# A change to a kernel

A Trainium2 kernel in raw Bass. Each change is traced through the code before it is run; then its result is given, and at the end why.

## The inputs

From the reference program:

~~~python
D_MODEL = 1024
BATCH = 1
SEQ = 256
DEPTH = 2
A_HEADS = 16
A_KV_HEADS = 4
A_HEAD_DIM = 64
A_REP = A_HEADS // A_KV_HEADS
IDX_HEADS = 8
IDX_DIM = 64
IDX_TOPK_MAX = 256
Q_BLOCK = 128
A_Q = A_HEADS * A_HEAD_DIM
A_KV = A_KV_HEADS * A_HEAD_DIM
A_IN = A_Q + 2 * A_KV + IDX_HEADS * IDX_DIM + IDX_DIM + IDX_HEADS
A_SPLITS = (A_Q, A_Q + A_KV, A_Q + 2 * A_KV, A_Q + 2 * A_KV + IDX_HEADS * IDX_DIM,
            A_Q + 2 * A_KV + IDX_HEADS * IDX_DIM + IDX_DIM)
B_HEADS = 4
B_DK = D_MODEL // 2 // B_HEADS
B_DV = D_MODEL // B_HEADS
B_GATE_RANK = 16
B_GATE_TAU = 16.0
B_CHUNK = 64
B_QK = B_HEADS * B_DK
B_V = B_HEADS * B_DV
B_IN = 2 * B_QK + 2 * B_V + B_GATE_RANK
B_SPLITS = (B_QK, 2 * B_QK, 2 * B_QK + B_V, 2 * B_QK + 2 * B_V)
D_FF = 4 * D_MODEL
ROPE_THETA = 500000.0
ROT_DIM = A_HEAD_DIM // 4
LN_EPS = 1e-5
RMS_EPS = 1e-6
DN_ALPHA = (2 * DEPTH) ** 0.25
DN_BETA = (8 * DEPTH) ** -0.25
N_A_LAYERS = (DEPTH + 1) // 2
N_B_LAYERS = DEPTH // 2
DEPTH_2 = 1
def setup_inputs(seed=0):
    out = dict(first_inputs(seed))
    for name, value in second_inputs(seed + 1).items():
        if name != "x":
            out[name + "_2"] = value
    return out
def setup_inputs(seed=0):
    import zlib
    import numpy as np
    out = dict(_drawn_inputs(seed))
    spreads = {}
    factors = {'b_b_a': 4.426,
     'b_g_norm': 8.0,
     'b_fgt_2': 32.856,
     'lam_q1_2': 4.431,
     'lam_k1_2': 3.186,
     'lam_k2_2': 2.822,
     'diff_norm_2': 2.768,
     'b_glu_2': 7.302,
     'conv_dw_b_2': 3.971,
     'conv_ln_g_2': 2.797,
     'conv_ln_b_2': 8.0,
     'b_gate_2': 8.0,
     'ffn_dw_b_2': 3.892}
    for name, (base, spread) in spreads.items():
        noise = np.random.default_rng([zlib.crc32(name.encode()), seed]).standard_normal(out[name].shape)
        drawn = base * np.exp(spread * noise) if base else spread * noise
        out[name] = __import__('jax').numpy.asarray(drawn.astype(out[name].dtype))
    for name, factor in factors.items():
        out[name] = (out[name] * factor).astype(out[name].dtype)
    return out
~~~

## The kernel

This version passes the check below. Parts that the changes do not touch are left out, as marked.

~~~python
import numpy as np
import concourse.bass as bass
from concourse import mybir
from concourse.alu_op_type import AluOpType as ALU
from contextlib import ExitStack
P = 128
S = 256
D = 1024
DB = D // P
RING = 4
# ... lines 11 to 16 stand in the diff
ALPHA = 4 ** 0.25
CONV_K = 31
CPAD = CONV_K - 1
FB = 22
VECTORS = [("ln_mix_g", 16), ("ln_mix_b", 16), ("ln_mlp_g", 16), ("ln_mlp_b", 16), ("b_b_a", 4), ("b_g_norm", 2),
           ("norm_mix_pre_2", 8), ("norm_mix_post_2", 8), ("norm_x_pre_2", 8), ("norm_x_post_2", 8),
           ("norm_mem_2", 8), ("norm_ffn_pre_2", 8), ("norm_ffn_post_2", 8), ("diff_norm_2", 1), ("b_glu_2", 8),
           ("conv_dw_b_2", 4), ("conv_ln_g_2", 4), ("conv_ln_b_2", 4), ("b_gate_2", 32), ("ffn_dw_b_2", 44),
           ("conv_dw_2", 4 * CONV_K), ("sc_w_2", 12), ("ffn_dw_2", 3 * 44)]
COL = {}
for _name, _n in VECTORS:
    COL[_name] = sum(n for m, n in VECTORS[:len(COL)])
NV = sum(n for _, n in VECTORS)
# ... lines 30 to 39 left out
U0 = {}
NU = 0
for _name, _n in UNITS:
    U0[_name] = NU
    NU += _n
GLA_FILL = {1: ("gr", 0), 3: ("gr", 1)}
def plan():
    job, last, n = {}, {}, [0]
    def add(name, i=0, unit=None, banks=1):
        job[name, i] = n[0]
        n[0] += banks
        if unit:
            last[U0[unit] + i] = n[0] - 1
    def units(name, count, banks=1):
        for i in range(count):
            add(name, i, name, banks)
    def norm(name, mean=False):
# ... lines 57 to 69 stand in the diff
    units("ao", 4); norm("ln0", True)
    for layer in range(2):
        for half in range(2):
            units(f"up{layer}{half}", 8); units(f"dn{layer}{half}", 8)
        norm(f"ln{2 * layer + 1}", True)
        if layer == 0:
            units("gq", 2); units("gk", 2); add("alow"); add("gate_a", 0); add("gate_a", 1)
            units("gv", 4)
# ... lines 78 to 105 left out
JOB, LAST = plan()
CONSTS = [("ident", P), ("ones", S), ("causal", S), ("chunk", S), ("perm", P), ("level", 7 * 64), ("scan", S),
          ("inv", 1), ("rot", 1), ("norot", 1), ("ln_eps", 1), ("rms_eps", 1), ("one", 1), ("zero", 1)]
CC = {}
for _name, _n in CONSTS:
    CC[_name] = sum(n for m, n in CONSTS[:len(CC)])
NC = sum(n for _, n in CONSTS)
def shape_constants():
# ... lines 114 to 136 left out
    inv = np.float32(500000.0) ** (-np.arange(0, 16, 2, dtype=np.float32) / np.float32(16))
# ... lines 138 to 144 left out
def build(nc, units_d, x_d, mem_d, pos_d, vec_d, const_d, narrow_a_d, narrow_b_d, narrow_f_d, w_a2_d, b_fgt_d, lam_d, out_d):
    f32, f32r = mybir.dt.float32, mybir.dt.float32r
    i32 = mybir.dt.int32
    ACT, AX = mybir.ActivationFunctionType, mybir.AxisListType
    ctx = ExitStack()
    with ctx:
        def sem(name):
            return ctx.enter_context(nc.semaphore(name))
        def sbuf(name, shape, dt=f32, where=ctx):
            return where.enter_context(nc.sbuf_tensor(name, shape, dt))
        raw = [sbuf(f"raw{i}", [P, UW]) for i in range(RING)]
        whi = [sbuf(f"whi{i}", [P, UW], f32r) for i in range(RING)]
        wlo = [sbuf(f"wlo{i}", [P, UW], f32r) for i in range(RING)]
# ... lines 158 to 161 left out
        consts = sbuf("consts", [P, NC])
        vec = sbuf("vec", [P, NV])
        hvec = sbuf("hvec", [P, 32 + 8 + 1])
        zsum = sbuf("zsum", [P, S])
        dev = sbuf("dev", [P, 8])
        inv = sbuf("inv", [P, 8])
# ... lines 168 to 170 left out
        def vcol(name, i=0):
            return vec[:, COL[name] + i:COL[name] + i + 1]
        ident, ones = const("ident"), const("ones", 0, P)
# ... lines 174 to 176 left out
        nmax = sbuf("nmax", [P, 2, 2])
        rsum = sbuf("rsum", [P, 2, 2])
        rinv = sbuf("rinv", [P, 2])
        squares_of = pr + lg
# ... lines 181 to 191 stand in the diff
        rbuf = [rbuf0, rbuf1]
        fh, fl, relu0, relu1, sqr0, sqr1 = stage(
            ("fh", [P, 16, S], f32r), ("fl", [P, 16, S], f32r), ("relu0", [P, 2, S]), ("relu1", [P, 2, S]),
            ("sqr0", [P, 2, S]), ("sqr1", [P, 2, S]))
        relu, sqr = [relu0, relu1], [sqr0, sqr1]
        narrow_b, w_a2, alow, gqT, gkT, gv_tok, rgate, gtmp, bcum, decay, qk, attnT, state1, state2 = stage(
            ("narrow_b", [P, DB, 16]), ("w_a2", [16, 512]), ("alow", [16, S]), ("gqT", [P, 4, S]), ("gkT", [P, 4, S]),
# ... lines 199 to 212 left out
        memT, xkT, xv_tok, xqT = stage(
            ("memT", [P, DB, S]), ("xkT", [P, 4, S]), ("xv_tok", [P, 2, 512]), ("xqT", [P, 4, S]))
        gh, gl, fpad0, fpad1, fconv, fth, fy = stage(
            ("gh", [P, FB, S], f32r), ("gl", [P, FB, S], f32r), ("fpad0", [P, 2, 2 + S]), ("fpad1", [P, 2, 2 + S]),
            ("fconv", [P, 2, 2, S]), ("fth", [P, 2, S]), ("fy", [P, 2, S]))
        fpad = [fpad0, fpad1]
        lin = [ctx.enter_context(nc.psum_tensor(f"lin{i}", [P, 2, S], f32)) for i in range(RING)]
        att = [ctx.enter_context(nc.psum_tensor(f"att{i}", [P, 512], f32)) for i in range(4)]
        raw_full = [sem(f"raw_full{i}") for i in range(RING)]
        hi_ready = sem("hi_ready")
        lo_ready = sem("lo_ready")
# ... lines 224 to 229 stand in the diff
        reduced, trig = sem("reduced"), sem("trig")
        roped, kswapped = sem("roped"), sem("kswapped")
        idx_acc = sem("idx_acc")
        lg_ready, neg_ready, exp_done, p_ready = sem("lg_ready"), sem("neg_ready"), sem("exp_done"), sem("p_ready")
        pT_psum, pT_sb, pv_psum, o_done = sem("pT_psum"), sem("pT_sb"), sem("pv_psum"), sem("o_done")
        a_exp, a_pT_psum, a_pT_sb, a_pv_psum, a_done = sem("a_exp"), sem("a_pT_psum"), sem("a_pT_sb"), sem("a_pv_psum"), sem("a_done")
        z_summed, centered, squared, normed = sem("z_summed"), sem("centered"), sem("squared"), sem("normed")
        paired, scaled, inv_ready = sem("paired"), sem("scaled"), sem("inv_ready")
        sqr_done, fhi, flo = sem("sqr_done"), sem("fhi"), sem("flo")
        softplus = sem("softplus")
        gr_tanh, lvl_arg, lvl_exp, lvl_qk, attn_acc = sem("gr_tanh"), sem("lvl_arg"), sem("lvl_exp"), sem("lvl_qk"), sem("attn_acc")
        state_psum, state_ready = sem("state_psum"), sem("state_ready")
        kd_ready, q_decayed, gla_squared, gla_y = sem("kd_ready"), sem("q_decayed"), sem("gla_squared"), sem("gla_y")
        fg_soft, fc_ready = sem("fg_soft"), sem("fc_ready")
# ... lines 244 to 250 stand in the diff
            for name, k in events:
                out[name] = n
                n += k
            return out
# ... lines 255 to 262 left out
        PAIRED = counts([(e, len(p)) for e, p in PAIRS.items()])
        INV = counts([(e, 1) for e in ("ln0", "ln1", "gla", "ln2", "ln3", "pre_mix", "ya", "conv", "mem", "post_mix", "pre_x",
                                       "post_x", "pre_ffn", "post_ffn")])
        SUMMED = {"ln0": 0, "ln1": 8, "ln2": 16, "ln3": 24}
        def per(n, g, step):
            return n if g is None else n + g * step
        def low_ready(eng, u, g=None):
            eng.wait_ge(lo_ready, per(u + 1, g, RING))
        def evacuated(eng, j, g=None):
            eng.wait_ge(evac[j % RING], per(j // RING + 1, g, 1))
        def filled(eng, j, g=None):
            eng.wait_ge(job_done, per(j + 1, g, RING))
        class Chain:
            def __init__(self, eng, s):
                self.eng, self.sem, self.n, self.g, self.step = eng, s, 0, None, 0
            def link(self, ins):
                ins.then_inc(self.sem, 1)
                self.n += 1
                self.eng.wait_ge(self.sem, per(self.n, self.g, self.step))
# ... lines 282 to 308 left out
        block = ctx.enter_context(nc.Block())
        @block.sync
        def _(sp):
            def load(u):
                if u >= RING:
                    low_ready(sp, u - RING)
                sp.dma_start(raw[u % RING][:], units_d[u]).then_inc(raw_full[u % RING], 16)
            load(0)
            sp.dma_start(h[:], x_d).then_inc(x_loaded, 16)
            for u in range(1, RING):
                load(u)
            for u in range(RING, NU):
                load(u)
            for c in range(4):
# ... lines 323 to 328 stand in the diff
            def bank(j, g=None):
                if j >= RING:
                    evacuated(pe, j - RING, g)
                return lin[j % RING]
            def three(out, w, a, first, last):
                mm(out, w[0], a[0], start=first, stop=False)
                mm(out, w[0], a[1], start=False, stop=False)
                return mm(out, w[1], a[0], start=False, stop=last)
            def tile(u, i, n=1):
                return (whi[u % RING][:, i * P:(i + n) * P], wlo[u % RING][:, i * P:(i + n) * P])
            def arrived(u, g=None):
                low_ready(pe, u, g)
            def unit_up(u, j, g=None):
                arrived(u, g)
                o = bank(j, g)
                for m in range(2):
                    for k in range(DB):
                        last = three(o[:, m, :], tile(u, m * DB + k), (xh[:, k, :], xl[:, k, :]), k == 0, k == DB - 1)
                last.then_inc(job_done, 1)
# ... lines 348 to 364 left out
            def unit_tok(u, j):
                arrived(u)
                o = bank(j)
                for t in range(2):
                    for k in range(DB):
                        at = slice(t * P, (t + 1) * P)
                        last = three(o[:, t, :], (xh[:, k, at], xl[:, k, at]), tile(u, 2 * k, 2), k == 0, k == DB - 1)
                last.then_inc(job_done, 1)
# ... lines 373 to 380 left out
            def ups(name, event=None):
                for i in range(COUNT[name]):
                    if event and i == 0:
                        unit_first(U0[name], JOB[name, 0], event)
                    else:
                        unit_up(U0[name] + i, JOB[name, i])
            def have(event, n=4):
                pe.wait_ge(split_lo, SPLIT[event] + n)
            def keep_warm(n):
                for _ in range(n):
                    mm(att[0][:, 0:P], ident, ident, start=True, stop=True)
# ... lines 392 to 422 left out
            def layer_norm(name):
                keep_warm(5)
                pe.wait_ge(z_summed, SUMMED[name] + DB)
                mm(bank(JOB[name + "_mean", 0])[:, 0, :], ones, zsum[:], start=True, stop=True).then_inc(job_done, 1)
# ... lines 427 to 472 left out
            def pair_scores(p):
                pe.wait_ge(roped, 5 + p // 2)
# ... lines 475 to 494 left out
            def pair_values(p):
# ... lines 496 to 498 left out
                o = att[2 + p % 2]
                for b in range(2):
                    q0, n = b * P, 2 - b
                    for at, w in ((0, v_tok[:, b, 64 * (p // 2):64 * (p // 2) + 64]), (S, ones[:, 0:64])):
                        for e in range(2):
# ... lines 504 to 520 stand in the diff
                    evacuated(pe, j)
# ... lines 522 to 535 stand in the diff
                for n, hd in enumerate(heads):
# ... lines 537 to 549 stand in the diff
                if s < 8:
                    pair_scores(s)
                if 2 <= s:
                    pair_values(s - 2)
# ... lines 554 to 556 left out
            keep_warm(9)
            ups("ao", "ao")
# ... lines 559 to 756 left out
            banks = [bank(JOB["xo", 0] + b) for b in range(2)]
# ... lines 758 to 786 left out
        def _(act):
# ... lines 788 to 790 left out
            def two(t, c):
                return t[:, 2 * c:2 * c + 2, :]
            def high_part(u, g=None, used=None):
                if u >= NU:
                    return
                act.wait_ge(raw_full[u % RING], per(16 * (u // RING + 1), g, 16))
                if u >= RING:
                    act.wait_ge(job_done, per(LAST[u - RING] + 1 if used is None else used, g, RING))
                f(whi[u % RING][:], raw[u % RING][:], ACT.Copy).then_inc(hi_ready, 1)
# ... lines 800 to 805 left out
            def copy(name, i, dst, scale=1.0):
                unit(name, i)
                j = JOB[name, i]
                f(dst, lin[j % RING][:], ACT.Copy, scale=scale).then_inc(evac[j % RING], 1)
            def split(event, src, ready, n=4):
                for c in range(n):
                    ready(c)
                    f(two(xh, c), two(src, c), ACT.Copy).then_inc(split_hi, 1)
# ... lines 814 to 822 left out
            def deviation(name, over, eps, n=2):
# ... lines 824 to 829 left out
                f(dev[:, 0:n], sums, ACT.Sqrt, scale=1.0 / over, bias=eps).then_inc(evac[j % RING], 1)
# ... lines 831 to 854 left out
            def att_transposed(u):
# ... lines 856 to 859 left out
                f(pT[u % 2][:, 0:n, :], att[2][:, 0:n * P].rearrange("p (n q) -> p n q", q=P), ACT.Copy).then_inc(pT_sb, 1)
            def att_result(u):
                act.wait_ge(pv_psum, u + 1)
                n = 1 if UNITS_ATT[u][0] == "D" else 2
                f(att_out(u), att[3][att_rows(u), 0:n * P], ACT.Copy).then_inc(o_done, 1)
            def att_step(s, u0, n):
                if 2 <= s < n + 2:
                    att_transposed(u0 + s - 2)
                if s < n:
# ... lines 869 to 902 stand in the diff
                    evacuated(act, j + e)
                    sc = scores[2 * (p % 2) + e]
                    for m in range(2):
                        w = P * (m + 1)
                        last = f(sc[:, m, 0:w], sc[:, m, 0:w], ACT.Exp, scale=-1.0, bias=amax[:, 2 * (p % 2) + e, m:m + 1])
                    last.then_inc(a_exp, 1)
            def pair_transposed(p):
                for e in range(2):
                    act.wait_ge(a_pT_psum, 2 * p + e + 1)
                    if p >= 2 and e == 0:
                        act.wait_ge(a_pv_psum, p - 1)
                    f(apT[2 * (p % 2) + e][:, 0:3, :], att[e][:, 0:3 * P].rearrange("p (n q) -> p n q", q=P), ACT.Copy).then_inc(a_pT_sb, 1)
# ... lines 915 to 920 stand in the diff
            passed("ao")
            layer_norm("ln0", "mlp0", lambda m: vcol("ln_mix_b", m))
            def mlp(layer):
                for half in range(2):
                    up, dn = f"up{layer}{half}", f"dn{layer}{half}"
                    base = 8 * (2 * layer + half)
                    with act.Fori(0, 2) as g:
                        for i in range(RING):
# ... lines 929 to 931 left out
                            f(relu[i % 2][:], lin[j % RING][:], ACT.Relu).then_inc(evac[j % RING], 1)
                            act.wait_ge(sqr_done, per(base + i + 1, g, RING))
                            f(fh[:, bass.ds(g * 8 + 2 * i, 2), :], sqr[i % 2][:], ACT.Copy).then_inc(fhi, 1)
# ... lines 935 to 947 left out
            f(alow[:], lin[j % RING][0:16, 0, :], ACT.Copy).then_inc(evac[j % RING], 1)
# ... lines 949 to 952 left out
            f(decay[:], decay[:], ACT.Ln, bias=one).then_inc(softplus, 1)
            def gla_fill(name, i):
                unit(name, i)
                f(two(rgate, i), lin[JOB[name, i] % RING][:], ACT.Tanh, scale=0.5).then_inc(gr_tanh, 1)
            def level_decay(l):
                act.wait_ge(lvl_arg, l + 1)
                f(decay[:], gtmp[:], ACT.Exp, scale=1.0 / 16).then_inc(lvl_exp, 1)
# ... lines 960 to 969 left out
            f(decay[:], bcum[:], ACT.Exp, scale=1.0 / 16).then_inc(lvl_exp, 1)
            f(gtmp[:], gtmp[:], ACT.Exp, scale=-1.0 / 16).then_inc(lvl_exp, 1)
# ... lines 972 to 974 left out
            for t in range(2):
                j = JOB["kd", t]
                filled(act, j)
                f(kd_tok[:, t, :], lin[j % RING][:].rearrange("p a s -> p (a s)"), ACT.Copy).then_inc(evac[j % RING], 1)
            for t in range(2):
                for i in range(2):
                    j = JOB["gla_o", 2 * t + i]
                    filled(act, j)
                    f(qk[:, 4 * i:4 * i + 4, t * P:(t + 1) * P], lin[j % RING][:].rearrange("p a (b s) -> p (a b) s", s=P), ACT.Copy).then_inc(evac[j % RING], 1)
# ... lines 984 to 998 left out
            act.dma_start(lamv[:], lam_d.partition_broadcast(P)).then_inc(mix_loaded, 16)
# ... lines 1000 to 1083 left out
            for i in range(2):
# ... lines 1085 to 1087 left out
                f(mtmp[i][:], two(conv, i), ACT.Tanh, scale=0.5).then_inc(conv_tanh, 1)
# ... lines 1089 to 1121 left out
            for c in range(4):
                j = JOB["xo", 0] + c
                filled(act, j)
                f(two(z, c), lin[j % RING][:], ACT.Copy).then_inc(evac[j % RING], 1)
# ... lines 1126 to 1129 left out
            deviation("pre_ffn", D, eps_rms)
            split("ffn", z, is_scaled("pre_ffn"))
            for s in range(FB + 2):
                if s < FB:
# ... lines 1134 to 1147 stand in the diff
                    act.wait_ge(ff_y, u + 1)
                    f(gh[:, u, :], fy[:, u % 2, :], ACT.Copy).then_inc(ff_hi, 1)
            for i in range(COUNT["fd"]):
                high_part(U0["fd"] + i + AHEAD)
            squares("post_ffn", z, lambda c: evacuated(act, JOB["fd", 2 * c + 1]))
            deviation("post_ffn", D, eps_rms)
        @block.vector
        def _(dve):
# ... lines 1156 to 1158 left out
            def two(t, c):
                return t[:, 2 * c:2 * c + 2, :]
            def over(row, n=2):
                return row[:, None, :].broadcast_to([P, n, S])
            def psum(j, g=None):
                filled(dve, j, g)
                return lin[j % RING]
            def read_out(ins, j):
                ins.then_inc(evac[j % RING], 1)
            def low_part(u, g=None):
                if u < NU:
                    dve.wait_ge(hi_ready, per(u + 1, g, RING))
                    v.tensor_tensor(wlo[u % RING][:], raw[u % RING][:], whi[u % RING][:].bitcast(f32), ALU.subtract).then_inc(lo_ready, 1)
            def next_low(name, i=None):
                for n in range(COUNT[name]) if i is None else (i,):
                    low_part(U0[name] + n + AHEAD)
            def low(event, src, c):
                dve.wait_ge(split_hi, SPLIT[event] + c + 1)
                v.tensor_tensor(two(xl, c), two(src, c), two(xh, c).bitcast(f32), ALU.subtract).then_inc(split_lo, 1)
            def inverse(name, n=2):
# ... lines 1179 to 1183 left out
                v.reciprocal(inv[:, 0:n], dev[:, 0:n]).then_inc(inv_ready, 1)
            def center(name, t, width, n=4):
                j = JOB[name + "_mean", 0]
                p = psum(j)
                for c in range(n):
                    ins = v.scalar_tensor_tensor(out=two(t, c), in0=over(p[:, 0, :]), scalar=-1.0 / width, in1=two(t, c), op0=ALU.mult, op1=ALU.add)
# ... lines 1190 to 1196 left out
            def scale(name, c, src, dst, g_name, i=0):
                j = JOB[name + "_rstd", 0]
                p = psum(j)
                for m in (2 * c, 2 * c + 1):
                    ins = v.scalar_tensor_tensor(out=dst[:, m, :], in0=src[:, m, :], scalar=vcol(g_name, i + m), in1=p[:, 0, :], op0=ALU.mult, op1=ALU.mult)
# ... lines 1202 to 1205 left out
            def layer_norm(name, layer, event, g_name, b_name):
                def bias(m):
                    return vcol(b_name, DB * layer + m)
                def low_biased(c):
                    dve.wait_ge(split_hi, SPLIT[event] + c + 1)
                    for m in (2 * c, 2 * c + 1):
                        ins = v.scalar_tensor_tensor(out=xl[:, m, :], in0=z[:, m, :], scalar=bias(m), in1=xh[:, m, :].bitcast(f32), op0=ALU.add, op1=ALU.subtract)
# ... lines 1213 to 1237 left out
            def rms_residual(name, g_name):
# ... lines 1239 to 1241 left out
                for c in range(4):
                    for m in (2 * c, 2 * c + 1):
                        ins = v.scalar_tensor_tensor(out=z[:, m, :], in0=z[:, m, :], scalar=vcol(g_name, m), in1=p[:, 0, :], op0=ALU.mult, op1=ALU.mult)
# ... lines 1245 to 1251 left out
            def add_up(m, n, g=None):
                v.tensor_tensor(zsum[:, None, :], zsum[:, None, :], z[:, m, :] if g is not None else z[:, m:m + 1, :], ALU.add).then_inc(z_summed, 1)
                dve.wait_ge(z_summed, per(n, g, RING))
# ... lines 1255 to 1276 left out
            def att_scale(u):
# ... lines 1278 to 1282 left out
                if UNITS_ATT[u][0] == "D":
                    link(v.tensor_tensor(rinv[:, 1:2], rinv[:, 1:2], lamt[:, 4:5], ALU.mult))
                    link(v.tensor_scalar(p1, p1, rinv[:, 1:2], None, ALU.mult))
                    last = v.scalar_tensor_tensor(out=p0, in0=p0, scalar=rinv[:, 0:1], in1=p1, op0=ALU.mult, op1=ALU.subtract)
# ... lines 1287 to 1289 left out
                last.then_inc(p_ready, 1)
            def att_step(s, u0, n):
                if s < n:
                    att_neg(u0 + s)
# ... lines 1294 to 1310 stand in the diff
                link(v.scalar_tensor_tensor(out=dst[:], in0=turns[:], scalar=-6.28125, in1=ang[:], op0=ALU.mult, op1=ALU.add))
# ... lines 1312 to 1324 stand in the diff
                p = psum(j)
                read_out(v.tensor_tensor(rtmp[:, 0:n, :], p[:, 0:n, :], over(sinT, n), ALU.mult), j)
                link(v.tensor_tensor(dst, dst, over(cosT, n), ALU.mult))
# ... lines 1328 to 1343 stand in the diff
                w = P * (t + 1)
                for n, hd in enumerate(heads):
                    first = i in (0, 2) and n == 0
                    ins = v.scalar_tensor_tensor(out=work[:, t, 0:w], in0=rbuf[i % 2][:, n * w:(n + 1) * w], scalar=iw[:, t, hd:hd + 1],
                                                 in1=const("causal", P * (1 - t), S) if first else work[:, t, 0:w], op0=ALU.mult, op1=ALU.add)
                    if n < len(heads) - 1:
# ... lines 1350 to 1356 stand in the diff
                    link(v.max(top8[:], work[:, t, 0:w]))
# ... lines 1358 to 1365 stand in the diff
                    filled(dve, j + e)
                    if p >= 2:
                        dve.wait_ge(a_pT_psum, 2 * (p - 2) + e + 1)
                    for m in range(2):
                        w = P * (m + 1)
                        last = v.tensor_tensor_reduce(out=scores[2 * (p % 2) + e][:, m, 0:w], in0=lin[(j + e) % RING][:, m, 0:w], in1=selbias[:, m, 0:w],
                                                      scale=-64 ** -0.5, scalar=3.0e38, op0=ALU.add, op1=ALU.min, accum_out=amax[:, 2 * (p % 2) + e, m:m + 1])
                    read_out(last, j + e)
            def pair_result(p):
                dve.wait_ge(a_pv_psum, p + 1)
                if p:
                    dve.wait_ge(a_done, p)
                o = att[2 + p % 2]
                link(v.reciprocal(asum[:], o[:, S:2 * S]))
                v.tensor_tensor(qT[:, p, :], o[:, 0:S], asum[:], ALU.mult).then_inc(a_done, 1)
# ... lines 1381 to 1390 stand in the diff
                low("ao", qT, c)
            residual("ao", "ln0")
            layer_norm("ln0", 0, "mlp0", "ln_mix_g", "ln_mix_b")
            def mlp(layer):
                for half in range(2):
                    up, dn = f"up{layer}{half}", f"dn{layer}{half}"
                    base = 8 * (2 * layer + half)
                    with dve.Fori(0, 2) as g:
                        for i in range(RING):
# ... lines 1400 to 1402 left out
                            dve.wait_ge(fhi, per(base + i + 1, g, RING))
                            at = bass.ds(g * 8 + 2 * i, 2)
                            v.tensor_tensor(fl[:, at, :], sqr[i % 2][:], fh[:, at, :].bitcast(f32), ALU.subtract).then_inc(flo, 1)
                    with dve.Fori(0, 2) as g:
                        for i in range(RING):
# ... lines 1408 to 1411 left out
                            if half == 0:
                                ins = v.scalar_tensor_tensor(out=z[:, m, :], in0=h[:, m, :], scalar=ALPHA, in1=p[:, 0:1, :], op0=ALU.mult, op1=ALU.add)
                            else:
                                ins = v.tensor_tensor(z[:, m, :], z[:, m, :], p[:, 0:1, :], ALU.add)
# ... lines 1416 to 1440 left out
            def level_args(l):
# ... lines 1442 to 1447 left out
                v.tensor_tensor(out[:, :, 1, :], b[:, :, 1, :], r, ALU.subtract).then_inc(lvl_arg, 1)
            def level_pairs(l):
# ... lines 1450 to 1453 left out
                for side, src in ((0, gkT), (1, gqT)):
                    part = [t.rearrange("p a (n two w) -> p (a n) two w", two=2, w=half)[:, :, side, :] for t in (qk[:, 4 * (l % 2):4 * (l % 2) + 4, :], src[:], decay[:])]
                    ins = v.tensor_tensor(part[0], part[1], part[2], ALU.mult)
# ... lines 1457 to 1511 left out
            for c in (1, 2):
                for i in range(2):
# ... lines 1514 to 1516 left out
                    for n in range(2):
                        hd = 2 * i + n
                        ins = v.scalar_tensor_tensor(out=state[c][:, hd, :], in0=state[c - 1][:, hd, :], scalar=decay[:, hd, c * 64 + 63:c * 64 + 64],
                                                     in1=att[2 * c - 2 + i][:, n * S:(n + 1) * S], op0=ALU.mult, op1=ALU.add)
                    ins.then_inc(state_ready, 1)
            def gated(hd):
                evacuated(dve, JOB["gla_o", hd // 2])
                evacuated(dve, JOB["gla_o", 2 + hd // 2])
                for dv in range(2):
                    m = 2 * hd + dv
                    ins = v.scalar_tensor_tensor(out=rgate[:, m, :], in0=rgate[:, m, :], scalar=vcol("b_g_norm", dv), in1=qk[:, m, :], op0=ALU.mult, op1=ALU.mult)
# ... lines 1528 to 1536 left out
            for hd in range(4):
                j = JOB["gla_rstd", hd // 2]
                p = psum(j)
                if hd % 2:
                    ins = v.scalar_tensor_tensor(out=two(qk, hd), in0=two(rgate, hd), scalar=0.5, in1=over(p[:, 1, :]), op0=ALU.mult, op1=ALU.mult)
                    read_out(ins, j)
                else:
                    ins = v.scalar_tensor_tensor(out=two(qk, hd), in0=two(rgate, hd), scalar=0.5, in1=over(p[:, 0, :]), op0=ALU.mult, op1=ALU.mult)
# ... lines 1545 to 1571 left out
            def conv_taps(n0, n1):
                for n in range(n0, min(n1, 4 * CONV_K)):
# ... lines 1574 to 1577 left out
                    else:
                        ins = v.scalar_tensor_tensor(out=conv[:, b, :], in0=x, scalar=w, in1=conv[:, b, :], op0=ALU.mult, op1=ALU.add)
# ... lines 1580 to 1583 left out
            def short_conv(i):
                evacuated(dve, JOB["s", 3 * i + 2])
                evacuated(dve, JOB["s", 3 * i + 1])
                for m in range(2):
                    b = 2 * i + m
                    acc = mtmp[1][:, m, :]
# ... lines 1590 to 1597 left out
            def branch_sum(n, b, i, event=None):
                for c in (2 * i, 2 * i + 1):
# ... lines 1600 to 1605 left out
                    else:
                        ins = v.scalar_tensor_tensor(out=two(z, c), in0=t[:], scalar=0.5, in1=two(z, c), op0=ALU.mult, op1=ALU.add)
# ... lines 1608 to 1612 left out
            for s in range(10):
                next_low(*(("c", s) if s < 4 else ("s", s - 4)))
                if s < 4 and s % 2:
# ... lines 1616 to 1619 left out
                    for m in range(2):
                        b = s - 1 + m
                        ins = v.scalar_tensor_tensor(out=upad[:, b, CPAD:], in0=p[:, m, :], scalar=vcol("b_glu_2", b), in1=mtmp[0][:, m, :], op0=ALU.add, op1=ALU.mult)
# ... lines 1623 to 1638 left out
            for i in range(1, 4):
# ... lines 1640 to 1643 left out
                elif i == 3:
                    for c in range(2):
                        j = JOB["ya_rstd", c]
                        p = psum(j)
                        for n in range(2):
                            hd = 2 * c + n
                            ins = v.scalar_tensor_tensor(out=aqT[:, hd, :], in0=aqT[:, hd, :], scalar=hvec[:, 40:41], in1=p[:, n, :], op0=ALU.mult, op1=ALU.mult)
# ... lines 1651 to 1679 left out
            for b in range(4):
                ins = v.scalar_tensor_tensor(out=conv[:, b, :], in0=conv[:, b, :], scalar=vcol("conv_ln_g_2", b), in1=p[:, 0, :], op0=ALU.mult, op1=ALU.mult)
# ... lines 1682 to 1726 left out
            for c in range(2):
                low("xo", xqT, c)
            next_low("xo")
            rms_residual("post_x", "norm_x_post_2")
            for i in range(2):
                link(v.memset(fpad[i][:, :, 0:2], 0.0))
            rms("pre_ffn", h, z, "norm_ffn_pre_2", "ffn")
            for s in range(FB + 2):
# ... lines 1735 to 1744 stand in the diff
                            link(ins)
                    ins.then_inc(ff_conv, 1)
                if 1 <= s < FB + 1:
                    u = s - 1
                    dve.wait_ge(ff_tanh, u + 1)
                    if u >= 2:
                        dve.wait_ge(ff_lo, u - 1)
                    link(v.scalar_tensor_tensor(out=fy[:, u % 2, :], in0=fth[:, u % 2, :], scalar=1.0, in1=fconv[:, u % 2, 0, :], op0=ALU.add, op1=ALU.mult))
                    v.scalar_tensor_tensor(out=fy[:, u % 2, :], in0=fy[:, u % 2, :], scalar=0.5, in1=fconv[:, u % 2, 1, :], op0=ALU.mult, op1=ALU.mult).then_inc(ff_y, 1)
                if s >= 2:
                    u = s - 2
                    dve.wait_ge(ff_hi, u + 1)
                    v.tensor_tensor(gl[:, u, :], fy[:, u % 2, :], gh[:, u, :].bitcast(f32), ALU.subtract).then_inc(ff_lo, 1)
# ... lines 1758 to 1784 left out
    g = {"iq": tiles_up(a, pairs(1536, 4)), "k": tiles_up(a, pairs(1024, 2)), "v": tiles_tok(a, 1280, 1),
         "q": tiles_up(a, pairs(0, 8)), "ao": tiles_up(i["a_w_o"][0], pairs(0, 8)),
         "gq": tiles_up(b, pairs(0, 4)), "gk": tiles_up(b, pairs(512, 4)), "gv": tiles_tok(b, 1024, 4),
         "gr": tiles_up(b, pairs(2048, 8)), "go": tiles_up(i["b_w_o"][0], pairs(0, 8)),
         "aq": tiles_up(w2, pairs(0, 4)), "ak": tiles_up(w2, pairs(512, 4)), "av": tiles_tok(w2, 1024, 2),
         "fq": tiles_up(w2, pairs(1536, 4)), "fk": tiles_up(w2, pairs(2048, 4)), "fv": tiles_tok(w2, 2560, 2)}
# ... lines 1791 to 1806 left out
    g["fu"] = tiles_up(up, [(P * b, P * (FB + b)) for b in range(FB)])
# ... lines 1808 to 1811 left out
def kernel(**inputs):
# ... lines 1813 to 1816 left out
    ik = a[:, 2048:2112]
# ... lines 1818 to 1838 left out
~~~

## The check

Each version is built for the chip and then run in the instruction-level simulator with its race detector on. The run must end, and the outputs must be finite and agree with the reference within bounds. A version can fail by a data race, a semaphore race, a deadlock, NaN or inf, wrong values, a read of memory that it has not written, or a refusal by the build. The simulator fills memory that was never written with NaN and refuses most reads of bytes that still belong to an earlier tile.

## Change 1, to the kernel above

~~~diff
--- before.py
+++ after.py
@@ -11,6 +11,7 @@
 UT = 16
 UW = UT * P
 AHEAD = 3
+POOL_LOWS = range(5, 11)
 NEG = -1.0e30
 TAKEN = -3.0e38
 TOPK = min(256, S // 4)
@@ -57,13 +58,14 @@
         if mean:
             add(name + "_mean")
         add(name + "_sq"); add(name + "_rstd")
-    units("iq", 2); add("ik"); add("iw"); add("rope", 0); add("rope", 1); add("rope", 2)
-    units("k", 1); units("v", 1); add("rope", 3)
-    for i in range(6):
+    add("ik"); units("iq", 2); add("iw"); add("rope", 0); add("rope", 1); add("rope", 2)
+    units("k", 1)
+    for i in range(4):
         add("idx", i)
-    units("q", 4)
-    add("rope", 4); add("rope", 5)
-    for p in range(8):
+    units("v", 1); add("idx", 4); add("idx", 5); add("rope", 3)
+    add("q", 0, "q"); add("rope", 4); add("q", 1, "q"); add("rope", 5); add("q", 2, "q")
+    add("scores", 0, banks=2); add("q", 3, "q")
+    for p in range(1, 8):
         if p in (2, 4):
             add("rope", 5 + p // 2)
         add("scores", p, banks=2)
@@ -181,11 +183,11 @@
         def stage(*tensors):
             with ExitStack() as own:
                 return [sbuf(t[0], t[1], t[2] if len(t) > 2 else f32, own) for t in tensors]
-        (narrow_a, qT, kT, kswap, v_tok, iqT, ikT, cosT, sinT, ang, turns, posi, iw, work, selbias, rbuf0, rbuf1, rtmp,
+        (narrow_a, qT, kT, kswap, v_tok, iqT, ikT, cosT, sinT, ang, turns, posi, iw, iwT, work, selbias, rbuf0, rbuf1, rtmp,
          top8, pT2, pT3, amax, asum) = stage(
             ("narrow_a", [P, DB, 136]), ("qT", [P, 8, S]), ("kT", [P, 2, S]), ("kswap", [P, 2, S]),
             ("v_tok", [P, 2, S]), ("iqT", [P, 4, S]), ("ikT", [P, 1, S]), ("cosT", [P, S]), ("sinT", [P, S]),
-            ("ang", [P, S]), ("turns", [P, S]), ("posi", [P, S], i32), ("iw", [P, 2, 8]), ("work", [P, 2, S]),
+            ("ang", [P, S]), ("turns", [P, S]), ("posi", [P, S], i32), ("iw", [P, 2, 8]), ("iwT", [P, S]), ("work", [P, 2, S]),
             ("selbias", [P, 2, S]), ("rbuf0", [P, 512]), ("rbuf1", [P, 512]), ("rtmp", [P, 2, S]), ("top8", [P, 8]),
             ("pT2", [P, 4, P]), ("pT3", [P, 4, P]), ("amax", [P, 4, 2]), ("asum", [P, S]))
         scores, apT = lg + pr, pT + [pT2, pT3]
@@ -224,6 +226,7 @@
         job_done = sem("job_done")
         evac = [sem(f"evac{i}") for i in range(RING)]
         x_loaded, consts_loaded, vec_loaded = sem("x_loaded"), sem("consts_loaded"), sem("vec_loaded")
+        cols_loaded, iw_rows = sem("cols_loaded"), sem("iw_rows")
         pos_loaded, narrow_a_loaded, gla_loaded = sem("pos_loaded"), sem("narrow_a_loaded"), sem("gla_loaded")
         mix_loaded, mem_loaded, out_stored = sem("mix_loaded"), sem("mem_loaded"), sem("out_stored")
         split_hi, split_lo = sem("split_hi"), sem("split_lo")
@@ -244,7 +247,7 @@
         lam_dot, lam_exp = sem("lam_dot"), sem("lam_exp")
         ya_squared, b_y, b_hi, b_lo = sem("ya_squared"), sem("b_y"), sem("b_hi"), sem("b_lo")
         mixed, conv_done, conv_normed, conv_tanh = sem("mixed"), sem("conv_done"), sem("conv_normed"), sem("conv_tanh")
-        ff_conv, ff_tanh, ff_y, ff_hi, ff_lo = sem("ff_conv"), sem("ff_tanh"), sem("ff_y"), sem("ff_hi"), sem("ff_lo")
+        ff_tap, ff_conv, ff_tanh, ff_y, ff_hi, ff_lo = sem("ff_tap"), sem("ff_conv"), sem("ff_tanh"), sem("ff_y"), sem("ff_hi"), sem("ff_lo")
         dve_step, act_step = sem("dve_step"), sem("act_step")
         def counts(events):
             n, out = 0, {}
@@ -323,6 +326,13 @@
                 sp.wait_ge(normed, NORMED["post_ffn"] + c + 1)
                 sp.dma_start(out_d[:, 2 * c:2 * c + 2, :], h[:, 2 * c:2 * c + 2, :]).then_inc(out_stored, 16)
             sp.wait_ge(out_stored, 64)
+        @block.gpsimd
+        def _(pool):
+            pool.wait_ge(idx_acc, 6)
+            pool.wait_ge(lo_ready, POOL_LOWS[0])
+            for u in POOL_LOWS:
+                pool.wait_ge(hi_ready, u + 1)
+                nc.gpsimd.tensor_tensor(wlo[u % RING][:], raw[u % RING][:], whi[u % RING][:].bitcast(f32), ALU.subtract).then_inc(lo_ready, 1)
         @block.tensor
         def _(pe):
             mm = nc.tensor.matmul
@@ -504,17 +514,21 @@
                             t = apT[2 * (p % 2) + e][:, 2 * b:2 * b + n, :]
                             last = mm(o[64 * e:64 * e + 64, at + q0:at + S], w, t, start=b == at == 0, stop=b == 1 and at == S)
                 last.then_inc(a_pv_psum, 1)
-            ups("iq", "x")
-            pe.wait_ge(consts_loaded, 16)
+            pe.wait_ge(dve_step, 1)
+            for _ in range(30):
+                mm(att[0][:, 0:P], zsum[:, 0:P], zsum[:, 0:P], start=True, stop=True)
+            pe.wait_ge(x_loaded, 16)
             pe.wait_ge(narrow_a_loaded, 16)
             o = bank(JOB["ik", 0])
             for k in range(DB):
-                last = mm(o[:, 0, :], narrow_a[:, k, 0:P], h[:, k, :], start=k == 0, stop=k == DB - 1)
+                last = mm(o[0:72, 0, :], narrow_a[:, k, 64:136], h[:, k, :], start=k == 0, stop=k == DB - 1)
             last.then_inc(job_done, 1)
+            ups("iq", "x")
+            pe.wait_ge(consts_loaded, 16)
+            pe.wait_ge(iw_rows, 1)
             o = bank(JOB["iw", 0])
             for t in range(2):
-                for k in range(DB):
-                    last = mm(o[:, t, 0:8], h[:, k, t * P:(t + 1) * P], narrow_a[:, k, P:P + 8], start=k == 0, stop=k == DB - 1)
+                last = nc.tensor.transpose(o[:, t, 0:8], iwT[64:72, t * P:(t + 1) * P], ident[64:72, 64:72])
             last.then_inc(job_done, 1)
             def rope(r, raw_jobs, src):
                 for j in raw_jobs:
@@ -522,14 +536,14 @@
                 o = bank(JOB["rope", r])
                 n = src.shape[1]
                 mm(o[:, 0:n, :], const("perm"), src, start=True, stop=True).then_inc(job_done, 1)
-            rope(0, [JOB["iq", 0]], iqT[:, 0:2, :])
-            rope(1, [JOB["iq", 1]], iqT[:, 2:4, :])
-            rope(2, [JOB["ik", 0]], ikT[:])
+            rope(0, [JOB["ik", 0]], ikT[:])
+            rope(1, [JOB["iq", 0]], iqT[:, 0:2, :])
+            rope(2, [JOB["iq", 1]], iqT[:, 2:4, :])
             ups("k")
-            unit_tok(U0["v"], JOB["v", 0])
-            rope(3, [JOB["k", 0]], kT[:])
             pe.wait_ge(roped, 3)
             for i in range(6):
+                if i == 4:
+                    unit_tok(U0["v"], JOB["v", 0])
                 o = bank(JOB["idx", i])
                 t, heads = (0, range(i, 8, 2)) if i < 2 else (1, [(0, 2), (4, 6), (1, 3), (5, 7)][i - 2])
                 w = P * (t + 1)
@@ -537,13 +551,16 @@
                     r = slice(64 * (hd % 2), 64 * (hd % 2) + 64)
                     last = mm(o[:].rearrange("p a s -> p (a s)")[:, n * w:(n + 1) * w], iqT[r, hd // 2, t * P:(t + 1) * P], ikT[r, 0, 0:w], start=True, stop=True)
                 last.then_inc(job_done, 1)
-            ups("q")
-            for i in range(2):
-                rope(4 + i, [JOB["q", i]], qT[:, 2 * i:2 * i + 2, :])
+            rope(3, [JOB["k", 0]], kT[:])
+            for i in range(3):
+                unit_up(U0["q"] + i, JOB["q", i])
+                if i < 2:
+                    rope(4 + i, [JOB["q", i]], qT[:, 2 * i:2 * i + 2, :])
             pe.wait_ge(kswapped, 2)
             evacuated(pe, JOB["v", 0])
-            keep_warm(14)
             for s in range(8 + 2):
+                if s == 1:
+                    unit_up(U0["q"] + 3, JOB["q", 3])
                 if s in (2, 4):
                     i = 1 + s // 2
                     rope(4 + i, [JOB["q", i]], qT[:, 2 * i:2 * i + 2, :])
@@ -869,34 +886,46 @@
                     att_exp(u0 + s)
                 if 3 <= s < n + 3:
                     att_result(u0 + s - 3)
+            act.dma_start(posi[:], pos_d.partition_broadcast(P)).then_inc(pos_loaded, 16)
+            act.dma_start(consts[:, CC["inv"]:], const_d[:, CC["inv"]:]).then_inc(cols_loaded, 16)
+            act.dma_start(narrow_a[:], narrow_a_d).then_inc(narrow_a_loaded, 16)
             act.wait_ge(dve_step, 1)
             chain.link(f(dev[:], zsum[:, 0:8], ACT.Copy))
             high_part(0)
-            act.dma_start(posi[:], pos_d.partition_broadcast(P)).then_inc(pos_loaded, 16)
-            act.dma_start(consts[:], const_d).then_inc(consts_loaded, 16)
+            act.dma_start(consts[:, 0:CC["inv"]], const_d[:, 0:CC["inv"]]).then_inc(consts_loaded, 16)
             split("x", h, lambda c: act.wait_ge(x_loaded, 16))
-            act.dma_start(narrow_a[:], narrow_a_d).then_inc(narrow_a_loaded, 16)
+            high_part(1)
             act.dma_start(vec[:], vec_d).then_inc(vec_loaded, 16)
-            for u in range(1, AHEAD):
-                high_part(u)
-            act.wait_ge(reduced, 2)
-            f(sinT[:], sinT[:], ACT.Sin).then_inc(trig, 1)
-            f(cosT[:], cosT[:], ACT.Sin).then_inc(trig, 1)
-            for i in range(2):
-                copy("iq", i, two(iqT, i))
             j = JOB["ik", 0]
             filled(act, j)
-            f(ikT[:, 0, :], lin[j % RING][:, 0, :], ACT.Copy).then_inc(evac[j % RING], 1)
+            f(iwT[64:72, :], lin[j % RING][64:72, 0, :], ACT.Copy).then_inc(iw_rows, 1)
+            for r in (0, 64):
+                last = f(ikT[r:r + 64, 0, :], lin[j % RING][0:64, 0, :], ACT.Copy)
+            last.then_inc(evac[j % RING], 1)
+            act.wait_ge(reduced, 1)
+            f(sinT[:], sinT[:], ACT.Sin).then_inc(trig, 1)
+            act.wait_ge(reduced, 2)
+            f(cosT[:], cosT[:], ACT.Sin).then_inc(trig, 1)
+            high_part(2)
+            for i in range(2):
+                copy("iq", i, two(iqT, i))
+            j = JOB["iw", 0]
+            filled(act, j)
+            f(iw[:], lin[j % RING][:, :, 0:8], ACT.Copy, scale=8 ** -0.5).then_inc(evac[j % RING], 1)
             copy("k", 0, kT[:])
-            copy("v", 0, v_tok[:])
             for i in range(6):
+                if i == 4:
+                    copy("v", 0, v_tok[:])
                 j = JOB["idx", i]
                 filled(act, j)
                 if i >= 2:
                     act.wait_ge(idx_acc, i - 1)
                 f(rbuf[i % 2][:], lin[j % RING][:].rearrange("p a s -> p (a s)"), ACT.Relu, scale=64 ** -0.5).then_inc(evac[j % RING], 1)
-            for i in range(4):
+            for i in range(3):
                 copy("q", i, two(qT, i))
+            act.wait_ge(roped, 4)
+            f(kswap[0:64, :, :], kT[64:128, :, :], ACT.Copy).then_inc(kswapped, 1)
+            f(kswap[64:128, :, :], kT[0:64, :, :], ACT.Copy).then_inc(kswapped, 1)
             def pair_exp(p):
                 j = JOB["scores", p]
                 for e in range(2):
@@ -915,6 +944,8 @@
             for s in range(8 + 1):
                 if s < 8:
                     pair_exp(s)
+                if s == 0:
+                    copy("q", 3, two(qT, 3))
                 if s:
                     pair_transposed(s - 1)
             split("ao", qT, lambda c: act.wait_ge(a_done, 2 * c + 2))
@@ -1134,14 +1165,17 @@
                     u = s
                     unit("fu", u)
                     if u >= 2:
-                        act.wait_ge(ff_conv, u - 1)
+                        act.wait_ge(ff_y, u - 1)
                     j = JOB["fu", u]
                     f(fpad[u % 2][:, :, 2:], lin[j % RING][:], ACT.Copy).then_inc(evac[j % RING], 1)
+                    evacuated(act, j)
+                    for m in range(2):
+                        b = FB * m + u
+                        last = f(fconv[:, u % 2, m, :], fpad[u % 2][:, m, 0:S], ACT.Identity, scale=vcol("ffn_dw_2", b), bias=vcol("ffn_dw_b_2", b))
+                    last.then_inc(ff_tap, 1)
                 if 1 <= s < FB + 1:
                     u = s - 1
                     act.wait_ge(ff_conv, u + 1)
-                    if u >= 2:
-                        act.wait_ge(ff_y, u - 1)
                     f(fth[:, u % 2, :], fconv[:, u % 2, 0, :], ACT.Tanh, scale=0.5).then_inc(ff_tanh, 1)
                 if s >= 2:
                     u = s - 2
@@ -1294,17 +1328,12 @@
                 if 1 <= s < n + 1:
                     att_scale(u0 + s - 1)
             link(v.memset(zsum[:], 0.0))
-            low_part(0)
-            for c in range(4):
-                low("x", h, c)
-            for u in range(1, AHEAD):
-                low_part(u)
             dve.wait_ge(pos_loaded, 16)
-            dve.wait_ge(consts_loaded, 16)
+            dve.wait_ge(cols_loaded, 16)
             link(v.tensor_copy(ang[:], posi[:]))
             link(v.tensor_scalar(ang[:], ang[:], const("inv"), None, ALU.mult))
             TURN, MAGIC = 2 * np.pi, 12582912.0
-            for quarter, dst in ((0.0, sinT), (0.25, cosT)):
+            def reduce(quarter, dst):
                 link(v.tensor_scalar(turns[:], ang[:], 1 / TURN, quarter, ALU.mult, ALU.add))
                 link(v.tensor_scalar(turns[:], turns[:], MAGIC, None, ALU.add))
                 link(v.tensor_scalar(turns[:], turns[:], MAGIC, None, ALU.subtract))
@@ -1312,13 +1341,16 @@
                 link(v.scalar_tensor_tensor(out=dst[:], in0=turns[:], scalar=-(TURN - 6.28125), in1=dst[:], op0=ALU.mult, op1=ALU.add))
                 link(v.tensor_scalar(dst[:], dst[:], quarter * TURN, 3.1415925, ALU.add, ALU.min))
                 v.tensor_scalar(dst[:], dst[:], -3.1415925, None, ALU.max).then_inc(reduced, 1)
-            dve.wait_ge(vec_loaded, 16)
-            link(v.tensor_scalar(hvec[:, 0:32], vec[:, COL["b_gate_2"]:COL["b_gate_2"] + 32], 0.5, None, ALU.mult))
-            link(v.tensor_scalar(hvec[:, 32:40], vec[:, COL["b_glu_2"]:COL["b_glu_2"] + 8], 0.5, None, ALU.mult))
-            link(v.tensor_scalar(hvec[:, 40:41], vcol("diff_norm_2"), 0.8, None, ALU.mult))
+            reduce(0.0, sinT)
+            low_part(0)
+            for c in range(4):
+                low("x", h, c)
+            reduce(0.25, cosT)
+            for u in range(1, AHEAD):
+                low_part(u)
+            next_low("iq")
             dve.wait_ge(trig, 2)
             link(v.tensor_scalar(cosT[:], cosT[:], const("rot"), const("norot"), ALU.mult, ALU.add))
-            next_low("iq")
             def rope(r, dst):
                 j = JOB["rope", r]
                 n = dst.shape[1]
@@ -1328,16 +1360,10 @@
                 evacuated(dve, j)
                 v.tensor_tensor(dst, dst, rtmp[:, 0:n, :], ALU.add).then_inc(roped, 1)
                 dve.wait_ge(roped, r + 1)
-            j = JOB["iw", 0]
-            read_out(v.tensor_scalar(iw[:], psum(j)[:, :, 0:8], 8 ** -0.5, None, ALU.mult), j)
-            rope(0, two(iqT, 0))
-            rope(1, two(iqT, 1))
-            next_low("k")
-            rope(2, ikT[:])
-            rope(3, kT[:])
-            next_low("v")
-            v.tensor_copy(kswap[0:64, :, :], kT[64:128, :, :]).then_inc(kswapped, 1)
-            v.tensor_copy(kswap[64:128, :, :], kT[0:64, :, :]).then_inc(kswapped, 1)
+            rope(0, ikT[:])
+            rope(1, two(iqT, 0))
+            rope(2, two(iqT, 1))
+            evacuated(dve, JOB["iw", 0])
             for i in range(6):
                 evacuated(dve, JOB["idx", i])
                 t, heads = (0, range(i, 8, 2)) if i < 2 else (1, [(0, 2), (4, 6), (1, 3), (5, 7)][i - 2])
@@ -1350,7 +1376,6 @@
                         link(ins)
                 ins.then_inc(idx_acc, 1)
                 dve.wait_ge(idx_acc, i + 1)
-            next_low("q", 0)
             for t in range(2):
                 w = P * (t + 1)
                 for _ in range(TOPK // 8):
@@ -1358,8 +1383,9 @@
                     link(v.match_replace(work[:, t, 0:w], top8[:], work[:, t, 0:w], TAKEN))
                 link(v.tensor_scalar(selbias[:, t, 0:w], work[:, t, 0:w], TAKEN, NEG, ALU.not_equal, ALU.mult))
                 link(v.tensor_tensor(selbias[:, t, 0:w], selbias[:, t, 0:w], const("causal", P * (1 - t), S), ALU.add))
-                next_low("q", t + 1)
+            rope(3, kT[:])
             rope(4, two(qT, 0))
+            rope(5, two(qT, 1))
             def pair_neg(p):
                 j = JOB["scores", p]
                 for e in range(2):
@@ -1381,10 +1407,13 @@
             for s in range(8 + 2):
                 if s < 8:
                     pair_neg(s)
-                if s in (0, 2, 4):
+                if s in (2, 4):
                     rope(5 + s // 2, two(qT, 1 + s // 2))
-                if s == 3:
-                    next_low("q", 3)
+                if s == 7:
+                    dve.wait_ge(vec_loaded, 16)
+                    link(v.tensor_scalar(hvec[:, 0:32], vec[:, COL["b_gate_2"]:COL["b_gate_2"] + 32], 0.5, None, ALU.mult))
+                    link(v.tensor_scalar(hvec[:, 32:40], vec[:, COL["b_glu_2"]:COL["b_glu_2"] + 8], 0.5, None, ALU.mult))
+                    link(v.tensor_scalar(hvec[:, 40:41], vcol("diff_norm_2"), 0.8, None, ALU.mult))
                 if s >= 2:
                     pair_result(s - 2)
             for c in range(4):
@@ -1735,10 +1764,9 @@
                 if s < FB:
                     u = s
                     next_low("fu", u)
-                    evacuated(dve, JOB["fu", u])
+                    dve.wait_ge(ff_tap, u + 1)
                     for m in range(2):
                         x, acc, b = fpad[u % 2][:, m, :], fconv[:, u % 2, m, :], FB * m + u
-                        link(v.tensor_scalar(acc, x[:, 0:S], vcol("ffn_dw_2", b), vcol("ffn_dw_b_2", b), ALU.mult, ALU.add))
                         link(v.scalar_tensor_tensor(out=acc, in0=x[:, 1:1 + S], scalar=vcol("ffn_dw_2", 2 * FB + b), in1=acc, op0=ALU.mult, op1=ALU.add))
                         ins = v.scalar_tensor_tensor(out=acc, in0=x[:, 2:2 + S], scalar=vcol("ffn_dw_2", 4 * FB + b), in1=acc, op0=ALU.mult, op1=ALU.add)
                         if m == 0:
~~~

### Trace

1. Hunks in order.
- `POOL_LOWS = range(5, 11)` is new.
- `plan()` is reordered, with `ik` first.
- `iwT` `[P, S]` joins the first stage.
- Semaphores `cols_loaded`, `iw_rows` and `ff_tap` are added.
- A `@block.gpsimd` program writes `wlo` and increments `lo_ready`.
- PE gets 30 warm matmuls on `zsum`, one 72-column `ik`/`iw` matmul, transposes for `iw`, and moved `v`, rope and `q` jobs.
- ACT gets earlier DMAs with `consts` split, the `iw`, `kswap` and `q` copies, and the first FFN tap.
- DVE loses the lows of units 5 to 10, `kswap`, the `iw` copy and the first tap. `reduce` is split and the `hvec` work moves to `s == 7`.

2. Job numbers from `plan()`: ik 0, iq 1-2, iw 3, rope0-2 4-6, k 7, idx0-3 8-11, v 12, idx4-5 13-14, rope3 15, q0 16, rope4 17, q1 18, rope5 19, q2 20, scores0 21-22, q3 23, scores1 24-25, rope6 26. PE issues ik, `ups("iq")`, iw, three ropes, k, idx with v at `i == 4`, rope3, then q0, rope4, q1, rope5, q2, scores 0, then q3 at `s == 1`. The two orders agree, so `job_done` counts the right jobs.

3. Do the bank waits form a cycle? Job 8 needs job 4 read (DVE rope0). Job 12 needs idx0 (ACT). Job 15 needs idx3, and ACT's relu 3 waits `idx_acc` 2. Job 19 needs rope3 on DVE. Scores 0 need jobs 17 and 18. q3 needs job 19, and DVE runs `rope(5, ...)` before the pair loop. ACT copies q3 after `pair_exp(0)`, and PE produces it at `s == 1`. None of these points forward.

4. The narrow matmul: `narrow_a[:, k, 64:136]` gives 72 rows into `o[0:72, 0, :]`. ACT reads only rows 0:64 and 64:72, so nothing unwritten is read. The old columns 0:128 fed all of `ikT` and 128:136 fed `iw`, which fits a duplicated `ik`; the packing itself is left out. `iwT[64:72]` is transposed with `ident[64:72, 64:72]`, eight rows from partition 64, after `pe.wait_ge(iw_rows, 1)` and `consts_loaded`. Output `o[:, t, 0:8]` is what ACT scales into `iw`. DVE then waits `evacuated(dve, JOB["iw", 0])`.

5. Split constants: DVE now waits only `cols_loaded`. It uses `const("inv")`, `rot` and `norot`, all at or after `CC["inv"]`. `causal` is in the other part. DVE reaches it after rope0's job, which PE issues after `pe.wait_ge(consts_loaded, 16)`, so that read is ordered. The Sin calls follow `reduced`, which follows `cols_loaded`. `hvec` and `vec_loaded` come at `s == 7`, before `layer_norm("ln0", ...)`.

6. `kswap` on ACT waits `roped` 4, which is `rope(3, kT)`. PE waits `kswapped` 2 before scores. The warm matmuls read `zsum` after `dve_step` 1, the linked memset.

7. FFN, at u = 0, 2, 21. ACT waits `ff_y >= u - 1` before rewriting `fpad[u % 2]` and `fconv[u % 2]`. At u = 2 that is unit 0's final product, after its taps. `evacuated(act, j)` orders ACT's own `fpad` write before its tap. DVE waits `ff_tap` u + 1. The removed guard on `fth`: Tanh of u runs at step u + 1, and step u already waited `ff_y >= u - 1`; for u = 21 that is 20. DVE needs `ff_tap` u + 1 at its step u, while ACT needs unit u - 2's product from DVE step u - 1. No cycle, and the arithmetic matches the removed `tensor_scalar`.

8. Space: `iwT` adds 1 KiB to the first stage, about 45 KiB by its printed shapes. The FFN stage is about 57 KiB from `gh`, `gl`, `fpad`, `fconv`, `fth` and `fy`. As `stage` releases its tensors, the peak need not grow.

9. Pool lows. Units: iq 0-1, k 2, v 3, q 4-7, ao 8-11, taking the plan's sequence, since UNITS is left out. The DVE retains 0, 1, 2 and `next_low("iq")` = 3, 4. The removed calls covered k 5, v 6 and q 7-10, precisely the Pool range. Operands are SBUF only, which suits GpSimd. Slot reuse: `hi_ready` u + 1 follows ACT's wait on `LAST[u - RING]`, so PE has left `wlo[u % RING]`.

10. Is `lo_ready` still a count of one ordered sequence? At the start, yes: `pool.wait_ge(lo_ready, POOL_LOWS[0])` puts Pool's unit 5 after DVE's five increments. At the end, DVE resumes with unit 11, `U0["ao"] + 0 + AHEAD`. `low_part(11)` waits only `hi_ready >= 12`. Does that imply Pool finished units 9 and 10?

11. Tracing back from `hi_ready` 12: `high_part(11)` waits `raw_full[3]` and job `LAST[7]` (q3). `load(11)` waits `low_ready(sp, 7)`, so `lo_ready >= 8`. q3 itself waits `lo_ready >= 8`. The pair jobs wait on no low. Even if ACT and DVE first wait for job `ao` 0, that brings `lo_ready >= 9`, which is unit 8 only. Waiting for ao 1 would bring 10. Only a wait for ao 2 would cover unit 10. The body of `residual` is left out, but unit 11 is needed for ao 3 and is the first unit that `next_low` names for `ao`.

12. Consequence: with Pool late, increments from unit 9 and from DVE's unit 11 can bring `lo_ready` to 11 before Pool's unit 10 lands. PE's `arrived(10)` waits 11, and `wlo[2]` could then be unwritten for that unit. The Trainium skill's overview says the engines run in parallel and synchronise only through semaphores, so issue on Pool gives DVE no order. In usual timing Pool finishes early, since `high_part(10)` runs near pair 0. The numbers would then be right, but the ordering is not enforced.

13. Weighing: the plan, banks, constants and FFN hold. The one open place is the handover of `lo_ready` back from Pool to DVE, where a wait for 10 or 11 may be met by increments of two unordered engines. A race detector would be expected to report this as a semaphore race; the unseen `residual` leaves some doubt.

Verdict before the run: it fails with a semaphore race (chance of passing: 37 in 100).

### Result

The version failed with a semaphore race.

~~~text
SemaphoreRace: DVE (I-11086) increments semaphore 105:lo_ready from 11 to 12 and is not ordered after SP (I-74)'s wait for it >= 9, which can be met by Pool (I-435) (incremented it to 9) and also by this update: on hardware the wait may pass after either.
~~~

## Trying a fix

Step 10 found it, and steps 11 to 13 hold. DVE's increment from 11 to 12 is `low_part(11)`; SP's wait for 9 is `load(12)`; Pool's increment to 9 is unit 8. DVE needs a wait on Pool's last count, 11, before its next low.

~~~diff
--- before.py
+++ after.py
@@ -1419,4 +1419,5 @@
             for c in range(4):
                 low("ao", qT, c)
+            dve.wait_ge(lo_ready, POOL_LOWS.stop)
             residual("ao", "ln0")
             layer_norm("ln0", 0, "mlp0", "ln_mix_g", "ln_mix_b")
~~~

`POOL_LOWS.stop` is 11, so DVE's increment to 12 follows every Pool increment that a wait for 6 to 11 counts. Pool's unit 10 needs `hi_ready` 11, likely given by ACT beside `copy("q", 3, ...)`, which needs nothing of DVE's `residual`, so no cycle is expected. No space changes. The remaining risk is a later fault, in the FFN taps or values, hidden by this stop. Chance of passing: 85 in 100.

The patched version passed the check.

The pass confirms that the one wait for 11 orders DVE's resumed increments; the patched version was not run on a chip. The patch cures the fault and keeps Pool's six lows. It gives up overlap between DVE's `residual("ao", "ln0")` and unfinished Pool lows. The forecast's account of `high_part(10)` was a guess at left-out lines, marked likely.

## Why change 1 failed

The rule: an increment that a wait did not count is safe when ordered after the wait or after the increments that the wait counted. The late handover gave neither; `hi_ready` 12 follows SP's `load(11)`, issued before `load(12)`'s wait. Before the change every low was on DVE, one queue incrementing in unit order.

A run on a chip could go wrong: engines synchronise only through semaphores by the Trainium skill's overview. If Pool lags, PE can read an old `wlo` or SP overwrite `raw` too soon. Left-out lines may narrow it.

The trace in hindsight. Step 10 decided it, by asking whether DVE's unit 11 is ordered after Pool's lows; steps 11 and 12 traced that `hi_ready` 12 does not show it. Step 11 cited SP's `load(11)` wait for 8 but not the next one, in `load(12)`, which is the reported one; step 13 named waits for 10 or 11, which likely suffer the same way but do not appear in the message. Step 11's "The pair jobs wait on no low" and its account of `residual` rest on left-out lines, as does step 12's placing of `high_part(10)`. Step 8 puts both stages slightly too high: by the printed shapes the first stage is about 44 KiB and the FFN stage about 56 KiB, which leaves its point standing. The failing result settles the doubt about `residual` as far as the reported pair: the left-out lines did not order it. The patched version's pass shows that the plan, banks, constants and FFN, which step 13 took to hold, pass the check.

To carry over. When part of a counted series of increments moves to another engine, check both handovers: for each wait for a lower count on that semaphore, the old producer's resumed increments must be ordered after that wait or after the increments which it counts, or each producer needs its own semaphore.
